# A change to a kernel

A Trainium2 kernel in raw Bass. Each change is traced through the code before it is run; then its result is given, and at the end why.

## The inputs

From the reference program:

~~~python
D_MODEL = 1024
BATCH = 1
SEQ = 1024
DEPTH = 1
D_MIX = D_MODEL
HEAD_DIM = 64
W_CONV = D_MIX // 4
W_SGU = D_MIX // 4
W_LRU = D_MIX // 2
H_CONV = W_CONV // HEAD_DIM
H_SGU = W_SGU // HEAD_DIM
H_LRU = W_LRU // HEAD_DIM
D_IN = 3 * W_CONV + 2 * W_SGU + 2 * W_LRU
CONV_A_WIDTH = 3
CONV_C_WIDTH = 4
CHUNK = 128
RGLRU_C = 8.0
N_EXPERTS = 32
TOP_K = 4
D_FF_EXPERT = D_MODEL
SWIGLU_LIMIT = 7.0
SWIGLU_ALPHA = 1.702
MOE_BLOCK = 128
N_MOD = 6
EPS = 1e-6
kernel_name = 'hybrid_conv_sgu_rglru_moe_adaln'
_drawn_inputs = setup_inputs
def setup_inputs(seed: int = 0) -> dict:
    key = jax.random.key(seed)
    ks = jax.random.split(key, 32)
    def nrm(k, shape, scale):
        return scale * jax.random.normal(k, shape, jnp.float32)
    u = jax.random.uniform(ks[16], (DEPTH, W_LRU), jnp.float32, minval=0.9, maxval=0.999)
    a0 = u ** (1.0 / RGLRU_C)
    rglru_lambda = jnp.log(a0) - jnp.log1p(-a0)
    return {
        'x': nrm(ks[0], (BATCH, SEQ, D_MODEL), 1.0),
        'c': nrm(ks[1], (BATCH, D_MODEL), 1.0),
        'norm1_g': 1.0 + nrm(ks[2], (DEPTH, D_MODEL), 0.02),
        'norm2_g': 1.0 + nrm(ks[3], (DEPTH, D_MODEL), 0.02),
        'w_ada': nrm(ks[4], (DEPTH, D_MODEL, N_MOD * D_MODEL), 0.2 * D_MODEL ** -0.5),
        'b_ada': nrm(ks[5], (DEPTH, N_MOD * D_MODEL), 0.02),
        'w_in': nrm(ks[6], (DEPTH, D_MODEL, D_IN), D_MODEL ** -0.5),
        'conv_a_w': nrm(ks[7], (DEPTH, CONV_A_WIDTH, W_CONV), CONV_A_WIDTH ** -0.5),
        'sgu_w': nrm(ks[8], (DEPTH, H_SGU, CHUNK, CHUNK), CHUNK ** -0.5),
        'sgu_b': 1.0 + nrm(ks[9], (DEPTH, H_SGU, CHUNK), 0.1),
        'sgu_ln_g': 1.0 + nrm(ks[10], (DEPTH, W_SGU), 0.02),
        'sgu_ln_b': nrm(ks[11], (DEPTH, W_SGU), 0.02),
        'conv_c_w': nrm(ks[12], (DEPTH, CONV_C_WIDTH, W_LRU), CONV_C_WIDTH ** -0.5),
        'conv_c_b': nrm(ks[13], (DEPTH, W_LRU), 0.02),
        'rglru_gate_w': nrm(ks[14], (DEPTH, 2, H_LRU, HEAD_DIM, HEAD_DIM), HEAD_DIM ** -0.5),
        'rglru_gate_b': nrm(ks[15], (DEPTH, 2, H_LRU, HEAD_DIM), 0.02),
        'rglru_lambda': rglru_lambda,
        'mix_norm_g': 1.0 + nrm(ks[17], (DEPTH, D_MIX), 0.02),
        'w_out': nrm(ks[18], (DEPTH, D_MIX, D_MODEL), D_MIX ** -0.5),
        'router_w': nrm(ks[19], (DEPTH, D_MODEL, N_EXPERTS), D_MODEL ** -0.5),
        'router_b': nrm(ks[20], (DEPTH, N_EXPERTS), 0.01),
        'expert_w1': nrm(ks[21], (DEPTH, N_EXPERTS, D_MODEL, 2 * D_FF_EXPERT), D_MODEL ** -0.5),
        'expert_b1': nrm(ks[22], (DEPTH, N_EXPERTS, 2 * D_FF_EXPERT), 0.01),
        'expert_w2': nrm(ks[23], (DEPTH, N_EXPERTS, D_FF_EXPERT, D_MODEL), D_FF_EXPERT ** -0.5),
        'expert_b2': nrm(ks[24], (DEPTH, N_EXPERTS, D_MODEL), 0.01),
        'final_norm_g': 1.0 + nrm(ks[25], (D_MODEL,), 0.02),
    }
def setup_inputs(seed=0):
    import zlib
    import numpy as np
    out = dict(_drawn_inputs(seed))
    spreads = {}
    factors = {'norm1_g': 7.444,
     'norm2_g': 5.266,
     'sgu_b': 5.975,
     'sgu_ln_g': 30.708,
     'sgu_ln_b': 33.997,
     'conv_c_b': 3.699,
     'rglru_gate_b': 8.0,
     'mix_norm_g': 8.0,
     'router_b': 7.367,
     'expert_b1': 25.751,
     'expert_b2': 64.0,
     'final_norm_g': 7.87}
    for name, (base, spread) in spreads.items():
        noise = np.random.default_rng([zlib.crc32(name.encode()), seed]).standard_normal(out[name].shape)
        drawn = base * np.exp(spread * noise) if base else spread * noise
        out[name] = __import__('jax').numpy.asarray(drawn.astype(out[name].dtype))
    for name, factor in factors.items():
        out[name] = (out[name] * factor).astype(out[name].dtype)
    return out
~~~

## The kernel

This version passes the check below. Parts that the changes do not touch are left out, as marked.

~~~python
import concourse.bass as bass
from concourse import mybir
from contextlib import ExitStack
P = 128
BANK = 512
def decoder_kernel(nc, x, c, norm1_g, norm2_g, w_ada, b_ada, w_in, conv_a_w, sgu_w, sgu_b, sgu_ln_g,
                   sgu_ln_b, conv_c_w, conv_c_b, gate_w, gate_b, lam, mix_g, w_out, router_w,
                   router_b, w1, b1, w2, b2, final_g, out):
    f32, f32r, bf16 = mybir.dt.float32, mybir.dt.float32r, mybir.dt.bfloat16
    i32, u32 = mybir.dt.int32, mybir.dt.uint32
    ALU, ACT, AX = mybir.AluOpType, mybir.ActivationFunctionType, mybir.AxisListType
    ds = bass.ds
    SEQ, D = x.shape[1], x.shape[2]
    TT, KT = SEQ // P, D // P
    E = router_w.shape[2]
    TOPK = 4
    FF = w2.shape[2]
    WC = conv_a_w.shape[2]
    WL = conv_c_w.shape[2]
    LJ, CJ = WL // P, WC // P
    NMOD = 6
    EPS = 1e-6
    LIMIT, ALPHA = 7.0, 1.702
    GELU_C, GELU_A = 0.7978845608028654, 0.044715
    PASS = 2 * P
    NPASS = E + SEQ * TOPK // PASS
    NBLK = 2 * (NPASS + 1)
    KU = KT // 2
    UNIT = KU * BANK
    PADROW = SEQ
    mod_d = nc.dram_tensor("mod_d", (NMOD * D,), f32, kind="Internal").ap()
# ... lines 32 to 37 left out
    pass_d = nc.dram_tensor("pass_d", (P, 2), i32, kind="Internal").ap()
    xf = x[0]
    outf = out[0]
    ctx = ExitStack()
    with ctx:
        def sb(name, shape, dt, where=ctx):
            return where.enter_context(nc.sbuf_tensor(name, shape, dt))
        def sem(name):
            return ctx.enter_context(nc.semaphore(name))
        rawA = sb("rawA", [P, 3, UNIT], f32)
        whi = sb("whi", [P, 3, KU, BANK], f32r)
        wlo = sb("wlo", [P, 3, KU, BANK], f32r)
# ... lines 50 to 56 stand in the diff
        wcur = sb("wcur", [P, 2], f32)
        xpad = sb("xpad", [P, 2], f32)
        mhalf = sb("mhalf", [P, TT], f32)
        front = ExitStack()
        hTh = sb("hTh", [P, KT, SEQ], f32r, front)
        hTl = sb("hTl", [P, KT, SEQ], f32r, front)
        yT = sb("yT", [P, KT, SEQ], f32, front)
        T = sb("T", [P, 5, SEQ], f32, front)
        ones = sb("ones", [P, P], f32, front)
        ccol = sb("ccol", [P, KT], f32, front)
# ... lines 67 to 69 left out
        lamc = sb("lamc", [P, LJ], f32, front)
        sp = sb("sp", [P, 6, LJ], f32, front)
        cw = sb("cw", [P, 4, LJ], f32, front)
        cb = sb("cb", [P, LJ], f32, front)
        caw = sb("caw", [P, 3, CJ], f32, front)
# ... lines 75 to 81 stand in the diff
        mv = sb("mv", [P, TT, 2], f32, front)
        ssq = sb("ssq", [P, KT, TT], f32, front)
        rg = sb("rg", [P, 3, TT], f32, front)
        modrow = sb("modrow", [1, 2, BANK], f32, front)
# ... lines 86 to 132 left out
        Wd = T[:, 2, 0:TT * E].rearrange("p (t e) -> p t e", e=E)
# ... lines 134 to 140 stand in the diff
        whi3 = sb("whi3", [P, KU, BANK], f32r, held)
        wlo3 = sb("wlo3", [P, KU, BANK], f32r, held)
# ... lines 143 to 154 left out
        last = ExitStack()
# ... lines 156 to 163 left out
        bk = [ctx.enter_context(nc.psum_tensor(f"bank{i}", [P, BANK], f32)) for i in range(8)]
# ... lines 165 to 180 stand in the diff
        s_h = sem("s_h")
        s_tp = sem("s_tp")
        s_thi = sem("s_thi")
        s_tlo = sem("s_tlo")
        s_hi = sem("s_hi")
        s_z = sem("s_z")
        s_ze = sem("s_ze")
        s_par = sem("s_par")
        s_lng = sem("s_lng")
        s_sgt = sem("s_sgt")
        s_sgc = sem("s_sgc")
        s_sa = sem("s_sa")
        s_sd = sem("s_sd")
        s_sp = sem("s_sp")
        s_sm = sem("s_sm")
# ... lines 196 to 211 left out
        s_x1 = [sem("s_x10"), sem("s_x11")]
# ... lines 213 to 272 left out
        f_a = sem("f_a")
# ... lines 274 to 280 stand in the diff
        TERMS = 9
# ... lines 282 to 296 stand in the diff
                return [(3 * WC, 2 * WC)]
            base = 3 * WC + 2 * WC
            if m[0] == "L":
                return [(base + WL + 2 * P * m[1], 2 * P), (base + 2 * P * m[1], 2 * P)]
            return [(WC * a + P * m[1], P) for a in range(3)]
        def raw_count(u):
# ... lines 303 to 311 stand in the diff
                groups += [(i, "tok", t) for t in range(TT)]
            elif m[0] == "L":
# ... lines 314 to 318 left out
        HS = SEQ // 2
# ... lines 320 to 344 left out
        def _(eng):
            small = 0
            def load(dst, src):
                nonlocal small
                eng.dma_start(dst, src).then_inc(s_small, 16)
                small += 16
# ... lines 351 to 357 stand in the diff
                    for s0, wd in columns(n):
                        src = w_in[0].rearrange("(k p) n -> p k n", p=P)[:, KU * h:KU * h + KU, s0:s0 + wd]
                        eng.dma_start(dst[:, :, at:at + wd], src).then_inc(s_raw[u % 3], 16)
                        at += wd
                else:
# ... lines 363 to 370 stand in the diff
                    load(gateW[64 * d:64 * d + 64, g, :, 64 * d:64 * d + 64],
# ... lines 372 to 377 left out
            load(cb[:, :], conv_c_b[0].rearrange("(j p) -> p j", p=P))
            for k in range(3):
# ... lines 380 to 411 stand in the diff
                for t in range(TT):
# ... lines 413 to 436 left out
            def w_unit(e, v):
                dst = (rawA if v % 6 < 3 else rawB)[:, v % 3, :].rearrange("p (k n) -> p k n", n=BANK)
                if v < 8:
                    ch, h = v // 2, v % 2
                    col = (ch % 2) * FF + (ch // 2) * BANK
                    w = w1[0, ds(e, 1)]
                else:
                    ch, h = (v - 8) % 2, (v - 8) // 2
                    col = ch * BANK
                    w = w2[0, ds(e, 1)]
                src = w.rearrange("a (k p) n -> p (a k) n", p=P)[:, KU * h:KU * h + KU, col:col + BANK]
                eng.dma_start(dst, src).then_inc(e_raw[v % 6], 16)
            def b1_chunk(e, ch):
# ... lines 450 to 456 stand in the diff
            for ch in range(2):
# ... lines 458 to 466 left out
            eng.dma_start(b2s, b2[0]).then_inc(s_b2, 16)
# ... lines 468 to 474 stand in the diff
                          slot_d.rearrange("(p b) c -> p b c", p=P)).then_inc(s_tab, 16)
# ... lines 476 to 510 left out
        def _(pool):
            pool.memset(ident[:, :], 0.0).then_inc(s_const, 1)
            pool.memset(ones[:, :], 1.0).then_inc(s_const, 1)
            pool.memset(mhalf[:, :], -0.5).then_inc(s_const, 1)
# ... lines 515 to 529 stand in the diff
            pool.wait_ge(s_h0, TT)
            power(rs[:, :], mv[:, :, 1], 1.0, s_sp, 0, TT)
# ... lines 532 to 627 left out
        def _(act):
# ... lines 629 to 631 left out
            def hi_unit(i):
# ... lines 633 to 640 left out
                A(whi[:, i % 3].rearrange("p k n -> p (k n)"), rawA[:, u % 3, :], ACT.Copy).then_inc(s_hi, 1)
# ... lines 642 to 651 stand in the diff
                for what in POINTS[point]:
                    if what != "a":
# ... lines 654 to 695 stand in the diff
            Y = T[:, 0:2, :].rearrange("p a (t n) -> p (a t) n", n=WC)
            act.wait_ge(s_sd, 4 * N_S + 3 * TT + 2 + 4)
# ... lines 698 to 705 left out
            for j in range(LJ):
# ... lines 707 to 716 left out
                act.wait_ge(s_ze, q0 + 2)
                act.wait_ge(s_small, SMALL)
# ... lines 719 to 726 stand in the diff
                for h in range(2):
                    A(T[:, 0, half(h)], bk[4 + h][:, :], ACT.Tanh, scale=0.5, bias=gateBh[:, 0, j:j + 1]).then_inc(s_la, 1)
# ... lines 729 to 888 left out
            for t in range(TT):
# ... lines 890 to 892 left out
                A(fsq[:, :], fx[:, t % 3, :], ACT.Square, accum_out=fss[:, t:t + 1]).then_inc(f_a, 1)
        @block.vector
        def _(dve):
# ... lines 896 to 962 stand in the diff
                ins.then_inc(s_par, 1)
                par += 1
                dve.wait_ge(s_par, par)
# ... lines 966 to 974 left out
            plink(V.tensor_scalar(sp[:, 5, :], lamc[:, :], -1.0, 0.0, ALU.mult, ALU.max))
            plink(V.scalar_tensor_tensor(sp[:, 5, :], sp[:, 4, :], 2.0, sp[:, 5, :], ALU.mult, ALU.add))
# ... lines 977 to 1049 stand in the diff
                def link(ins):
                    nonlocal ld
                    ins.then_inc(s_ld, 1)
# ... lines 1053 to 1055 left out
                dve.wait_ge(s_la, la + 1)
# ... lines 1057 to 1064 stand in the diff
                link(V.tensor_scalar(T[:, 1, :], T[:, 0, :], 1.0, None, ALU.add))
# ... lines 1066 to 1109 left out
            for i in range(2 * TT):
# ... lines 1111 to 1125 left out
                if i >= 2:
                    dve.wait_ge(s_x1[i % 2], 16 * (i // 2))
# ... lines 1128 to 1134 stand in the diff
            def logits(t):
# ... lines 1136 to 1319 left out
        def _(pe):
            mm = nc.tensor.matmul
            tok_at = lambda t: slice(P * t, P * t + P)
            half = lambda h: slice(HS * h, HS * h + HS)
            sums = 0
            ada_unit = [u for u, o in enumerate(order) if o[0] == "ada" and o[2] == 1]
            split_unit = [u for u, o in enumerate(order) if o[0] != "ada"]
            def stream(point):
# ... lines 1328 to 1337 stand in the diff
                for i, ((ah, al), (bh, bl)) in enumerate(pairs):
                    mm(dst, ah, bh, start=i == 0, stop=False)
# ... lines 1340 to 1368 stand in the diff
                    pairs = [((hTh[:, k, tok_at(b)], hTl[:, k, tok_at(b)]), (wh(k), wl(k))) for k in range(KT)]
                else:
                    c0 = slice(P * a, P * a + P)
# ... lines 1372 to 1381 stand in the diff
            pe.wait_ge(s_sd, 4 * N_S + 3 * TT + 2)
            pe.wait_ge(s_sgc, 2)
            V_ = yT[:, 2 * CJ + 2:2 * CJ + 4, :].rearrange("p a (t n) -> p (a t) n", n=WC)
            for h in range(4):
                mm(bk[4 + h][:, :], sgW[:, h, :], V_[:, :, 64 * h:64 * h + 64], start=True, stop=True).then_inc(s_sm, 1)
            Y = T[:, 0:2, :].rearrange("p a (t n) -> p (a t) n", n=WC)
# ... lines 1388 to 1405 left out
            def squares(tile):
                for t in range(TT):
                    last = mm(bk[4][:, t:t + 1], T[:, tile, tok_at(t)], ones[:, 0:1], start=True, stop=True)
                last.then_inc(s_ls, 1)
            q = TT + 3
            for j in range(LJ):
                q0 = first_group[1] + 4 * j
                while q < q0 + 4:
# ... lines 1414 to 1421 stand in the diff
                pe.wait_ge(s_la, N_LA * j + 10)
                squares(3)
            for j in range(CJ):
                q0 = first_group[1 + LJ // 2 + j]
                while q < min(q0 + 9, len(groups)):
                    group(q)
                    q += 1
                pe.wait_ge(s_ca, N_CA * j + 2)
# ... lines 1430 to 1436 stand in the diff
                        pe.wait_ge(s_yl, KT)
                        pe.wait_ge(s_ze, len(groups))
# ... lines 1439 to 1575 left out
def kernel(**inputs):
# ... lines 1577 to 1582 left out
    for name in _INS:
        a = _np.ascontiguousarray(inputs[name])
        arrays[f"in_{name}_dram"] = a
        args.append(nc.dram_tensor(f"in_{name}_dram", a.shape, _mybir.dt.from_np(a.dtype), kind="ExternalInput").ap())
    for i, (shape, dtype) in enumerate(_OUTS):
        dt = _mybir.dt.from_np(_np.dtype(dtype))
        args.append(nc.dram_tensor(f"out_{i}_dram", shape, dt, kind="ExternalOutput").ap())
# ... lines 1590 to 1593 left out
~~~

## The check

Each version is built for the chip and then run in the instruction-level simulator with its race detector on. The run must end, and the outputs must be finite and agree with the reference within bounds. A version can fail by a data race, a semaphore race, a deadlock, NaN or inf, wrong values, a read of memory that it has not written, or a refusal by the build. The simulator fills memory that was never written with NaN and refuses most reads of bytes that still belong to an earlier tile. The race detector takes semaphore waits and drains, with what follows from them, as order. Queue order serves between TensorE's matmuls and transposes, except in the row-tile case below; on another engine it does not order a compute instruction's write after an earlier compute instruction's read, whatever the distance. It also counts as data races, when nothing orders them, two engines on one PSUM bank and 32-partition quadrant, reads included; two matmuls from different row tiles of one tiling mode into one bank and quadrant; and two Pool instructions in which different Q7 cores both read or both write the same 16 partitions, the cores being counted from each operand's start partition. A wait on an engine's compute instruction covers its earlier compute instructions. Most reads of SBUF or PSUM bytes last written under another tensor's name are refused, padding included.

## Change 1, to the kernel above

~~~diff
--- before.py
+++ after.py
@@ -50,7 +50,7 @@
         ident = sb("ident", [P, P], f32)
         idx_tab = sb("idx_tab", [P, NBLK], u32)
         wgt_tab = sb("wgt_tab", [P, NBLK], f32)
-        pass_tab = sb("pass_tab", [1, 2 * P], i32)
+        pass_tab = sb("pass_tab", [1, NBLK], i32)
         tiny = sb("tiny", [P, 3], f32)
         idx_g = sb("idx_g", [P, 2], u32)
         idx_s = sb("idx_s", [P, 2], u32)
@@ -75,7 +75,8 @@
         mixg = sb("mixg", [P, KT], f32, front)
         sgW = sb("sgW", [P, 4, P], f32, front)
         sgB = sb("sgB", [P, 4], f32, front)
-        acc = sb("acc", [P, BANK], f32, front)
+        acc = sb("acc", [P, 2, BANK], f32, front)
+        brows = sb("brows", [NMOD * D // BANK, BANK], f32, front)
         ss = sb("ss", [P, TT], f32, front)
         rs = sb("rs", [P, TT], f32, front)
         bnst = sb("bnst", [P, TT, 6], f32, front)
@@ -134,7 +135,10 @@
         init_tab = T[:, 2, 512:512 + 2 * NBLK].bitcast(i32).rearrange("p (b c) -> p b c", c=2)
         b2s = T[0:E, 0, :]
         stage = T[:, 4, :].rearrange("p (a n) -> p a n", a=2)
-        lng = T[:, 4, 0:2 * WC].rearrange("p (a n) -> p a n", a=2)
+        lng = yT[:, 2, 0:2 * WC].rearrange("p (a n) -> p a n", a=2)
+        x_slot = lambda t: T[:, 0, :] if t == 4 else yT[:, (4 + t if t < 4 else t - 1), :]
+        Z_AT = (T[:, 1, :], T[:, 0, :], T[:, 2, :], T[:, 1, :])
+        W_AT = (yT[:, 3, :], T[:, 4, :], T[:, 3, :], yT[:, 3, :])
         front.close()
         held = ExitStack()
         rawB = sb("rawB", [P, 3, UNIT], f32, held)
@@ -165,16 +169,17 @@
         s_const = sem("s_const")
         s_small = sem("s_small")
         s_raw = [sem(f"s_raw{i}") for i in range(3)]
+        s_ccol = sem("s_ccol")
+        s_brows = sem("s_brows")
         s_used = sem("s_used")
+        s_usede = sem("s_usede")
         s_adap = sem("s_adap")
         s_adam = sem("s_adam")
         s_adac = sem("s_adac")
-        s_adab = sem("s_adab")
         s_adad = [sem("s_adad0"), sem("s_adad1")]
-        s_brow = [sem("s_brow0"), sem("s_brow1")]
         s_bc = sem("s_bc")
         s_A = sem("s_A")
-        s_x = [sem("s_x0"), sem("s_x1")]
+        s_x = [sem(f"s_x{i}") for i in range(5)]
         s_sq = sem("s_sq")
         s_rp = sem("s_rp")
         s_h0 = sem("s_h0")
@@ -274,7 +279,7 @@
         f_p = sem("f_p")
         f_o = [sem(f"f_o{i}") for i in range(3)]
         e_end = sem("e_end")
-        SMALL = 16 * 19
+        SMALL = 16 * 18
         N_S, N_LD, N_LA, N_CD, N_CA = 5, 14, 11, 4, 3
         R_MASK, R_WD, R_RANK, R_SLOT, R_PASS = 7, 12, 24, 33, 44
         POOL_UNITS = (5, 10)
@@ -282,15 +287,22 @@
         PAR_DONE = 2 + 5 + (TERMS - 1) + 5
         ZEROED = 3
         MIX = ["S"] + [("L", j) for j in range(LJ // 2)] + [("C", j) for j in range(CJ)]
-        order = [("ada", n, h) for n in range(4) for h in range(2)]
-        rest = [("ada", n, h) for n in range(4, NMOD * D // BANK) for h in range(2)]
-        for i, m in enumerate(MIX):
-            order += [("mix", i, h) for h in range(2)]
-            order += rest[4 * i:4 * i + 4] if i + 1 < len(MIX) else rest[4 * i:]
+        ada = lambda a, b: [("ada", n, h) for n in range(a, b) for h in range(2)]
+        mix = lambda i: [("mix", i, h) for h in range(2)]
+        order = ada(0, 3) + mix(0) + ada(3, 6) + mix(1) + ada(6, 9) + mix(2) + ada(9, NMOD * D // BANK)
+        for i in range(3, len(MIX)):
+            order += mix(i)
         order += [("out", n, h) for n in range(2) for h in range(2)]
         split = [u for u in order if u[0] != "ada"]
         NF = len(order)
         ADA = [n for k, n, h in order if k == "ada" and h == 0]
+        NOW = 4
+        on_pe = lambda i: i % 2 == 1 or i >= NOW
+        freed = []
+        for k, n, h in order:
+            on = s_usede if k == "ada" and on_pe(n) else s_used
+            freed.append((on, 1 + sum(f[0] is on for f in freed)))
+        USED = sum(f[0] is s_used for f in freed)
         def columns(i):
             m = MIX[i]
             if m == "S":
@@ -303,9 +315,9 @@
             return 16 * sum(dmas(order[v]) for v in range(u % 3, u + 1, 3))
         def dmas(unit):
             return len(columns(unit[1])) if unit[0] == "mix" else 1
-        POINTS = {"start": ["a"] * 4 + [0, 1], "h": ["a"] * 2 + [2], "gating": [3],
-                  "mixing": ["a"] * 2 + [4], "lru1": [5] + ["a"] * 2 + [6], "lru3": [7] + ["a"] * 2 + [8],
-                  "conv0": [9, 10], "conv1": [11, 12], "out0": [13]}
+        POINTS = {"start": ["a"] * 3 + [0, 1] + ["a"], "h": [2], "gating": [3], "mixing": ["a"] * 2,
+                  "lru0": ["a"] * 2 + [4], "lru1": ["a", 5], "lru2": ["a"] * 2, "lru3": ["a", 6, 7],
+                  "conv0": [8, 9, 10], "conv1": [11, 12], "out0": [13]}
         groups = []
         for i, m in enumerate(MIX):
             if m == "S":
@@ -351,7 +363,7 @@
             def unit(u):
                 kind, n, h = order[u]
                 if u >= 3:
-                    eng.wait_ge(s_used, u - 2)
+                    eng.wait_ge(*freed[u - 3])
                 dst = rawA[:, u % 3, :].rearrange("p (k n) -> p k n", n=BANK)
                 if kind == "mix":
                     at = 0
@@ -363,8 +375,22 @@
                     w = (w_ada if kind == "ada" else w_out)[0].rearrange("(k p) n -> p k n", p=P)
                     eng.dma_start(dst, w[:, KU * h:KU * h + KU, BANK * n:BANK * n + BANK])\
                        .then_inc(s_raw[u % 3], 16)
-            load(ccol[:, :], c[0].rearrange("(k p) -> p k", p=P))
+            def x_tile(t):
+                if t >= 5:
+                    eng.wait_ge(s_h0, t - 4)
+                    eng.wait_ge(s_sq, t - 4)
+                eng.dma_start(x_slot(t), xf[P * t:P * t + P, :]).then_inc(s_x[t % 5], 16)
+            eng.dma_start(ccol[:, :], c[0].rearrange("(k p) -> p k", p=P)).then_inc(s_ccol, 16)
             for u in range(3):
+                unit(u)
+            eng.dma_start(brows[:, :], b_ada[0].rearrange("(i n) -> i n", n=BANK)).then_inc(s_brows, 16)
+            x_tile(0)
+            x_tile(1)
+            for u in range(3, 6):
+                unit(u)
+                x_tile(u - 1)
+            eng.dma_start(yT[:, 2, :], norm1_g[0:1, :].to_broadcast([P, D])).then_inc(s_bc, 16)
+            for u in range(6, 10):
                 unit(u)
             for d in range(2):
                 for g in range(2):
@@ -380,32 +406,19 @@
                 load(caw[:, k, :], conv_a_w[0, k].rearrange("(j p) -> p j", p=P))
             load(mixg[:, :], mix_g[0].rearrange("(j p) -> p j", p=P))
             load(sgB[:, :], sgu_b[0].rearrange("h t -> t h"))
-            load(yT[:, 3, 0:4 * P].rearrange("p (h s) -> p h s", s=P), sgu_w[0].rearrange("h t s -> t h s"))
+            load(sgW[:, :, :], sgu_w[0].rearrange("h t s -> t h s"))
             assert small == SMALL
-            for u in range(3, 8):
+            for t in range(5, TT):
+                x_tile(t)
+            eng.wait_ge(s_A, 1)
+            eng.dma_start(lng[:, 0, :], sgu_ln_g[0:1, :].to_broadcast([P, WC])).then_inc(s_lng, 16)
+            eng.dma_start(lng[:, 1, :], sgu_ln_b[0:1, :].to_broadcast([P, WC])).then_inc(s_lng, 16)
+            for u in range(10, NF):
                 unit(u)
-            eng.wait_ge(s_adad[0], 32)
-            eng.wait_ge(s_adad[1], 32)
-            eng.dma_start(yT[:, 0, :], mod_d[0:D].rearrange("(a n) -> a n", a=1).to_broadcast([P, D]))\
-               .then_inc(s_bc, 16)
-            eng.dma_start(yT[:, 1, :], mod_d[D:2 * D].rearrange("(a n) -> a n", a=1).to_broadcast([P, D]))\
-               .then_inc(s_bc, 16)
-            eng.dma_start(yT[:, 2, :], norm1_g[0:1, :].to_broadcast([P, D])).then_inc(s_bc, 16)
-            for u in range(8, NF):
-                unit(u)
-                if u == 10:
-                    for t in range(TT):
-                        if t >= 2:
-                            eng.wait_ge(s_h0, t - 1)
-                            eng.wait_ge(s_sq, t - 1)
-                        eng.dma_start(T[:, t % 2, :], xf[P * t:P * t + P, :]).then_inc(s_x[t % 2], 16)
-                    eng.wait_ge(s_sq, TT)
-                    eng.dma_start(lng[:, 0, :], sgu_ln_g[0:1, :].to_broadcast([P, WC])).then_inc(s_lng, 16)
-                    eng.dma_start(lng[:, 1, :], sgu_ln_b[0:1, :].to_broadcast([P, WC])).then_inc(s_lng, 16)
             eng.wait_ge(s_yl, KT)
             eng.wait_ge(s_ls, LJ + CJ)
-            eng.wait_ge(s_adad[0], 16 * (NMOD * D // BANK // 2))
-            eng.wait_ge(s_adad[1], 16 * (NMOD * D // BANK // 2))
+            for i in range(2):
+                eng.wait_ge(s_adad[i], 16 * ((len(ADA) - NOW) // 2))
             eng.dma_start(T[:, 4, :], mod_d[2 * D:3 * D].rearrange("(a n) -> a n", a=1).to_broadcast([P, D]))\
                .then_inc(s_bc2, 16)
             for n in range(2):
@@ -450,7 +463,7 @@
                 col = (ch % 2) * FF + (ch // 2) * BANK
                 eng.dma_start(b1s[:, ch % 2, :], b1[0, ds(e, 1), col:col + BANK].to_broadcast([P, BANK]))\
                    .then_inc(e_b1[ch % 2], 16)
-            eng.wait_ge(s_used, NF)
+            eng.wait_ge(s_used, USED)
             eng.wait_ge(s_o, 6 * TT)
             for v in range(6):
                 w_unit(0, v)
@@ -468,7 +481,7 @@
             eng.wait_ge(s_r, R_PASS)
             eng.dma_start(pass_d, pcoli).then_inc(s_pt, 16)
             eng.wait_ge(s_pt, 16)
-            eng.dma_start(pass_tab[0:1, :], pass_d.rearrange("p c -> (p c)").rearrange("(a n) -> a n", a=1))\
+            eng.dma_start(pass_tab[0:1, :], pass_d[0:NPASS + 1, :].rearrange("p c -> (p c)").rearrange("(a n) -> a n", a=1))\
                .then_inc(s_ptl, 16)
             eng.wait_ge(s_scat, 16 * TT * TOPK)
             eng.dma_start(T[:, 3, 0:2 * NBLK].bitcast(i32).rearrange("p (b c) -> p b c", c=2),
@@ -515,15 +528,17 @@
             pool.wait_ge(s_const, 3)
             pool.affine_select(out=ident[:, :], in_=ident[:, :], compare_op=ALU.not_equal, fill=1.0,
                                base=0, pattern=[[-1, P]], channel_multiplier=1).then_inc(s_const, 1)
-            pool.wait_ge(s_small, SMALL)
-            sg = yT[:, 3, 0:4 * P].rearrange("p (h s) -> p h s", s=P)
-            pool.affine_select(out=sg, in_=sg, compare_op=ALU.is_ge, fill=0.0, base=0,
-                               pattern=[[0, 4], [-1, P]], channel_multiplier=1).then_inc(s_const, 1)
             def power(dst, src, scale, done, step, n, e=1):
                 pool.tensor_scalar(dst, src, scale, EPS, ALU.mult, ALU.add).then_inc(done, 1)
                 pool.wait_ge(done, step + 1)
                 pool.tensor_tensor(dst, dst, mhalf[:, 0:n], ALU.pow).then_inc(done, 1)
-            for t in range(TT):
+            for t in range(5):
+                pool.wait_ge(s_sq, t + 1)
+                power(rs[:, t:t + 1], ss[:, t:t + 1], 1.0 / D, s_rp, 2 * t, 1)
+            pool.wait_ge(s_small, SMALL)
+            pool.affine_select(out=sgW[:, :, :], in_=sgW[:, :, :], compare_op=ALU.is_ge, fill=0.0, base=0,
+                               pattern=[[0, 4], [-1, P]], channel_multiplier=1).then_inc(s_const, 1)
+            for t in range(5, TT):
                 pool.wait_ge(s_sq, t + 1)
                 power(rs[:, t:t + 1], ss[:, t:t + 1], 1.0 / D, s_rp, 2 * t, 1)
             pool.wait_ge(s_sd, 4 * N_S + 2 * TT)
@@ -642,10 +657,6 @@
             def copy_group(q, dst):
                 act.wait_ge(s_z, q + 1)
                 A(dst, bk[q % 3][:, :], ACT.Copy).then_inc(s_ze, 1)
-            act.wait_ge(s_par, 2)
-            A(sp[:, 1, :], sp[:, 0, :], ACT.Exp, scale=-1.0).then_inc(s_sgc, 1)
-            act.wait_ge(s_sgt, 1)
-            A(sgW[:, :, :].rearrange("p h t -> p (h t)"), bk[7][:, :], ACT.Copy).then_inc(s_sgc, 1)
             rows = 0
             def stream(point):
                 nonlocal rows
@@ -654,42 +665,63 @@
                         hi_unit(what)
                         continue
                     i, rows = rows, rows + 1
-                    col = slice(BANK * ADA[i], BANK * ADA[i] + BANK)
-                    if i >= 1:
-                        act.wait_ge(s_adad[(i - 1) % 2], 16 * ((i - 1) // 2 + 1))
-                    act.dma_start(modrow[0:1, 1, :], b_ada[0:1, col]).then_inc(s_brow[i % 2], 16)
                     act.wait_ge(s_adam, i + 1)
-                    A(modrow[0:1, 0, :], bk[3][0:1, :], ACT.Copy).then_inc(s_adac, 1)
-                    act.wait_ge(s_adab, i + 1)
-                    act.dma_start(mod_d[col].rearrange("(a n) -> a n", a=1), modrow[0:1, 0, :])\
-                       .then_inc(s_adad[i % 2], 16)
+                    if i < NOW:
+                        A(yT[:, i // 2, half(i % 2)], bk[3][:, :], ACT.Copy).then_inc(s_adac, 1)
+                        continue
+                    n = i - NOW
+                    if n >= 2:
+                        act.wait_ge(s_adad[n % 2], 16 * (n // 2))
+                    A(modrow[0:1, n % 2, :], bk[3][0:1, :], ACT.Copy).then_inc(s_adac, 1)
+                    act.wait_ge(s_adac, i + 1)
+                    act.dma_start(mod_d[BANK * ADA[i]:BANK * ADA[i] + BANK].rearrange("(a n) -> a n", a=1),
+                                  modrow[0:1, n % 2, :]).then_inc(s_adad[n % 2], 16)
+            def square(t):
+                act.wait_ge(s_x[t % 5], 16 * (t // 5 + 1))
+                if t:
+                    act.wait_ge(s_sq, t)
+                A(T[:, 4, :], x_slot(t), ACT.Square, accum_out=ss[:, t:t + 1]).then_inc(s_sq, 1)
+            for t in range(5):
+                square(t)
             stream("start")
-            for t in range(TT + 1):
-                if t < TT:
-                    act.wait_ge(s_x[t % 2], 16 * (t // 2 + 1))
-                    if t:
-                        act.wait_ge(s_sq, t)
-                    A(T[:, 4, :], T[:, t % 2, :], ACT.Square, accum_out=ss[:, t:t + 1]).then_inc(s_sq, 1)
-                if t >= 1:
+            act.wait_ge(s_par, 2)
+            A(sp[:, 1, :], sp[:, 0, :], ACT.Exp, scale=-1.0).then_inc(s_sgc, 1)
+            def z_token(t):
+                if t == 2:
+                    act.wait_ge(s_h0, 5)
+                    act.wait_ge(s_sq, 5)
+                if t == 4:
+                    act.wait_ge(s_tp, 2 * TT)
+                if t == 6:
+                    act.wait_ge(s_sd, N_S)
+                copy_group(t, Z_AT[t // 2][:, BANK * (t % 2):BANK * (t % 2) + BANK])
+            for t in range(TT + 2):
+                if 1 <= t <= TT:
                     for h in range(2):
                         q = 2 * (t - 1) + h
                         act.wait_ge(s_tp, q + 1)
                         A(hTh[:, 4 * h:4 * h + 4, tok_at(t - 1)],
                           bk[4 + q % 4][:, :].rearrange("p (k s) -> p k s", s=P), ACT.Copy).then_inc(s_thi, 1)
+                if 5 <= t + 3 < TT:
+                    square(t + 3)
+                if 3 <= t < TT + 1:
+                    z_token(t - 3)
             stream("h")
             for b in range(TT // 2):
-                z, w = 2 * (b % 2), 2 * (b % 2) + 1
+                if b == 1:
+                    act.wait_ge(s_sq, TT)
+                if b == 2:
+                    act.wait_ge(s_tp, 2 * TT)
+                if b == 3:
+                    for t in (6, 7):
+                        z_token(t)
+                act.wait_ge(s_ze, 2 * b + 2)
+                A(W_AT[b], Z_AT[b], ACT.Square).then_inc(s_sa, 1)
                 if b == 0:
-                    act.wait_ge(s_h0, TT)
-                    act.wait_ge(s_tp, 2 * TT)
-                if b >= 2:
-                    act.wait_ge(s_sd, N_S * (b - 1))
-                for t in (2 * b, 2 * b + 1):
-                    copy_group(t, T[:, z, BANK * (t % 2):BANK * (t % 2) + BANK])
-                act.wait_ge(s_ze, 2 * b + 2)
-                A(T[:, w, :], T[:, z, :], ACT.Square).then_inc(s_sa, 1)
+                    act.wait_ge(s_sgt, 1)
+                    A(sgW[:, :, :].rearrange("p h t -> p (h t)"), bk[7][:, :], ACT.Copy).then_inc(s_sgc, 1)
                 act.wait_ge(s_sd, N_S * b + 2)
-                A(T[:, w, :], T[:, w, :], ACT.Tanh, scale=GELU_C).then_inc(s_sa, 1)
+                A(W_AT[b], W_AT[b], ACT.Tanh, scale=GELU_C).then_inc(s_sa, 1)
                 if b == 2:
                     stream("gating")
             stream("mixing")
@@ -719,8 +751,7 @@
                 if j:
                     act.wait_ge(s_lg, 2 * j)
                 A(T[:, 1, :], T[:, 0, :], ACT.Identity, scale=cw[:, 3, j:j + 1], bias=cb[:, j:j + 1]).then_inc(s_la, 1)
-                if j % 2:
-                    stream(f"lru{j}")
+                stream(f"lru{j}")
                 act.wait_ge(s_ld, N_LD * j + 3)
                 act.wait_ge(s_par, PAR_DONE)
                 act.wait_ge(s_lg, 2 * j + 1)
@@ -896,67 +927,119 @@
             V = nc.vector
             half = lambda h: slice(HS * h, HS * h + HS)
             tok_at = lambda t: slice(P * t, P * t + P)
-            used = 0
             lows = 0
+            sums = 0
             adap = 0
-            def lo_unit():
-                nonlocal used, lows
-                assert order[used][0] != "ada", order[used]
-                dve.wait_ge(s_hi, lows + 1)
-                V.tensor_tensor(wlo[:, lows % 3].rearrange("p k n -> p (k n)"), rawA[:, used % 3, :],
-                                whi[:, lows % 3].rearrange("p k n -> p (k n)").bitcast(f32),
-                                ALU.subtract).then_inc(s_used, 1)
-                used += 1
-                lows += 1
             def ada_sum(i):
-                nonlocal used, adap
-                if i == 0:
-                    dve.wait_ge(s_small, SMALL)
-                else:
-                    dve.wait_ge(s_adam, i)
+                nonlocal adap
+                dst = acc[:, i // 2, :]
                 for h in range(2):
-                    assert order[used] == ("ada", ADA[i], h), (order[used], i, h)
-                    dve.wait_ge(s_raw[used % 3], raw_count(used))
+                    u = order.index(("ada", ADA[i], h))
+                    dve.wait_ge(s_raw[u % 3], raw_count(u))
                     for k in range(KU):
-                        w = rawA[:, used % 3, BANK * k:BANK * k + BANK]
+                        w = rawA[:, u % 3, BANK * k:BANK * k + BANK]
                         ck = ccol[:, KU * h + k:KU * h + k + 1]
                         if h == 0 and k == 0:
-                            ins = V.tensor_scalar(acc[:, :], w, ck, None, ALU.mult)
+                            ins = V.tensor_scalar(dst, w, ck, None, ALU.mult)
                         else:
                             if k:
                                 dve.wait_ge(s_adap, adap)
                             else:
-                                dve.wait_ge(s_used, used)
-                            ins = V.scalar_tensor_tensor(acc[:, :], w, ck, acc[:, :], ALU.mult, ALU.add)
+                                dve.wait_ge(s_used, freed[u - 1][1])
+                            ins = V.scalar_tensor_tensor(dst, w, ck, dst, ALU.mult, ALU.add)
                         if k < KU - 1:
                             ins.then_inc(s_adap, 1)
                             adap += 1
                     ins.then_inc(s_used, 1)
-                    used += 1
-            def ada_bias(i):
-                dve.wait_ge(s_adac, i + 1)
-                dve.wait_ge(s_brow[i % 2], 16 * (i // 2 + 1))
-                V.tensor_tensor(modrow[0:1, 0, :], modrow[0:1, 0, :], modrow[0:1, 1, :], ALU.add).then_inc(s_adab, 1)
-            sums = 0
             def stream(point):
-                nonlocal sums
-                due = None
-                for what in POINTS[point] + [None]:
+                nonlocal lows, sums
+                for what in POINTS[point]:
                     if what == "a":
-                        ada_sum(sums)
-                    if due is not None:
-                        ada_bias(due)
-                        due = None
-                    if what == "a":
-                        due, sums = sums, sums + 1
-                    elif what is not None:
-                        assert what == lows
-                        lo_unit()
+                        if not on_pe(sums):
+                            ada_sum(sums)
+                        sums += 1
+                        continue
+                    assert what == lows
+                    dve.wait_ge(s_hi, lows + 1)
+                    V.tensor_tensor(wlo[:, lows % 3].rearrange("p k n -> p (k n)"), rawA[:, order.index(split[lows]) % 3, :],
+                                    whi[:, lows % 3].rearrange("p k n -> p (k n)").bitcast(f32),
+                                    ALU.subtract).then_inc(s_used, 1)
+                    lows += 1
             V.memset(gateW[0:64, :, :, 64:P], 0.0)
             V.memset(gateW[64:P, :, :, 0:64], 0.0).then_inc(s_par, 1)
-            dve.wait_ge(s_small, SMALL)
-            V.scalar_tensor_tensor(sp[:, 0, :], lamc[:, :], -1.0, lamc[:, :], ALU.mult, ALU.max).then_inc(s_par, 1)
+            dve.wait_ge(s_ccol, 16)
             stream("start")
+            dve.wait_ge(s_bc, 16)
+            dve.wait_ge(s_adac, NOW)
+            V.scalar_tensor_tensor(yT[:, 1, :], yT[:, 1, :], 1.0, yT[:, 2, :], ALU.add, ALU.mult).then_inc(s_A, 1)
+            dve.wait_ge(s_A, 1)
+            def h_low(t):
+                for h in range(2):
+                    q = 2 * t + h
+                    dve.wait_ge(s_thi, q + 1)
+                    V.tensor_tensor(hTl[:, 4 * h:4 * h + 4, tok_at(t)], bk[4 + q % 4][:, :].rearrange("p (k s) -> p k s", s=P),
+                                    hTh[:, 4 * h:4 * h + 4, tok_at(t)].bitcast(f32), ALU.subtract).then_inc(s_tlo, 1)
+            for t in range(TT):
+                dve.wait_ge(s_rp, 2 * t + 2)
+                dve.wait_ge(s_x[t % 5], 16 * (t // 5 + 1))
+                if t >= 2:
+                    dve.wait_ge(s_tp, 2 * (t - 2) + 2)
+                V.scalar_tensor_tensor(T[:, 2 + t % 2, :], x_slot(t), rs[:, t:t + 1], yT[:, 1, :],
+                                       ALU.mult, ALU.mult).then_inc(s_h0, 1)
+                dve.wait_ge(s_h0, t + 1)
+                V.tensor_tensor(T[:, 2 + t % 2, :], T[:, 2 + t % 2, :], yT[:, 0, :], ALU.add).then_inc(s_h, 1)
+                if t >= 1:
+                    h_low(t - 1)
+                if t == 3:
+                    dve.wait_ge(s_small, SMALL)
+                    V.scalar_tensor_tensor(sp[:, 0, :], lamc[:, :], -1.0, lamc[:, :], ALU.mult, ALU.max).then_inc(s_par, 1)
+            h_low(TT - 1)
+            stream("h")
+            U_ = yT[:, 2 * CJ:2 * CJ + 2, :].rearrange("p a (t n) -> p (a t) n", n=WC)
+            V_ = yT[:, 2 * CJ + 2:2 * CJ + 4, :].rearrange("p a (t n) -> p (a t) n", n=WC)
+            sd = 0
+            def slink(ins):
+                nonlocal sd
+                ins.then_inc(s_sd, 1)
+                sd += 1
+                dve.wait_ge(s_sd, sd)
+            for b in range(TT // 2):
+                z, w = Z_AT[b], W_AT[b]
+                dve.wait_ge(s_sa, 2 * b + 1)
+                slink(V.tensor_scalar(w, w, GELU_A, 1.0, ALU.mult, ALU.add))
+                slink(V.tensor_tensor(w, w, z, ALU.mult))
+                dve.wait_ge(s_sa, 2 * b + 2)
+                slink(V.scalar_tensor_tensor(w, w, 1.0, z, ALU.add, ALU.mult))
+                g = w.rearrange("p (t n) -> p t n", n=2 * WC)
+                slink(V.tensor_scalar(U_[:, 2 * b:2 * b + 2, :], g[:, :, 0:WC], 0.5, None, ALU.mult))
+                slink(V.tensor_scalar(V_[:, 2 * b:2 * b + 2, :], g[:, :, WC:2 * WC], 0.5, None, ALU.mult))
+                if b == 2:
+                    stream("gating")
+            stream("mixing")
+            for t in range(TT):
+                V.bn_stats(bnst[:, t, :], V_[:, t, :]).then_inc(s_sd, 1)
+            sd += TT
+            for t in range(TT):
+                dve.wait_ge(s_sd, sd)
+                V.bn_aggr(mv[:, t, :], bnst[:, t, :]).then_inc(s_sd, 1)
+            sd += TT
+            dve.wait_ge(s_sp, 2)
+            for t in range(TT):
+                V.tensor_scalar(V_[:, t, :], V_[:, t, :], mv[:, t, 0:1], rs[:, t:t + 1], ALU.subtract,
+                                ALU.mult).then_inc(s_sd, 1)
+            sd += TT
+            dve.wait_ge(s_sd, sd)
+            dve.wait_ge(s_lng, 32)
+            slink(V.tensor_tensor(V_, V_, lng[:, 0:1, :].to_broadcast([P, TT, WC]), ALU.mult))
+            slink(V.tensor_tensor(V_, V_, lng[:, 1:2, :].to_broadcast([P, TT, WC]), ALU.add))
+            assert sd == 4 * N_S + 3 * TT + 2
+            Y = T[:, 0:2, :].rearrange("p a (t n) -> p (a t) n", n=WC)
+            for h in range(4):
+                dve.wait_ge(s_sm, h + 1)
+                V.scalar_tensor_tensor(Y[:, :, 64 * h:64 * h + 64], bk[4 + h][:, :].rearrange("p (t n) -> p t n", n=64),
+                                       sgB[:, h:h + 1], U_[:, :, 64 * h:64 * h + 64], ALU.add,
+                                       ALU.mult).then_inc(s_sd, 1)
+            sd += 4
             par = 2
             def plink(ins):
                 nonlocal par
@@ -977,73 +1060,6 @@
             plink(V.tensor_scalar(sp[:, 5, :], sp[:, 5, :], 2.0, None, ALU.mult))
             plink(V.tensor_scalar(gateBh[:, :, :], gateB[:, :, :], 0.5, None, ALU.mult))
             assert par == PAR_DONE, par
-            dve.wait_ge(s_bc, 48)
-            V.scalar_tensor_tensor(yT[:, 1, :], yT[:, 1, :], 1.0, yT[:, 2, :], ALU.add, ALU.mult).then_inc(s_A, 1)
-            dve.wait_ge(s_A, 1)
-            def h_low(t):
-                for h in range(2):
-                    q = 2 * t + h
-                    dve.wait_ge(s_thi, q + 1)
-                    V.tensor_tensor(hTl[:, 4 * h:4 * h + 4, tok_at(t)], bk[4 + q % 4][:, :].rearrange("p (k s) -> p k s", s=P),
-                                    hTh[:, 4 * h:4 * h + 4, tok_at(t)].bitcast(f32), ALU.subtract).then_inc(s_tlo, 1)
-            for t in range(TT):
-                dve.wait_ge(s_rp, 2 * t + 2)
-                dve.wait_ge(s_x[t % 2], 16 * (t // 2 + 1))
-                if t >= 2:
-                    dve.wait_ge(s_tp, 2 * (t - 2) + 2)
-                V.scalar_tensor_tensor(T[:, 2 + t % 2, :], T[:, t % 2, :], rs[:, t:t + 1], yT[:, 1, :],
-                                       ALU.mult, ALU.mult).then_inc(s_h0, 1)
-                dve.wait_ge(s_h0, t + 1)
-                V.tensor_tensor(T[:, 2 + t % 2, :], T[:, 2 + t % 2, :], yT[:, 0, :], ALU.add).then_inc(s_h, 1)
-                if t >= 1:
-                    h_low(t - 1)
-            h_low(TT - 1)
-            stream("h")
-            U_ = yT[:, 2 * CJ:2 * CJ + 2, :].rearrange("p a (t n) -> p (a t) n", n=WC)
-            V_ = yT[:, 2 * CJ + 2:2 * CJ + 4, :].rearrange("p a (t n) -> p (a t) n", n=WC)
-            sd = 0
-            def slink(ins):
-                nonlocal sd
-                ins.then_inc(s_sd, 1)
-                sd += 1
-                dve.wait_ge(s_sd, sd)
-            for b in range(TT // 2):
-                z, w = 2 * (b % 2), 2 * (b % 2) + 1
-                dve.wait_ge(s_sa, 2 * b + 1)
-                slink(V.tensor_scalar(T[:, w, :], T[:, w, :], GELU_A, 1.0, ALU.mult, ALU.add))
-                slink(V.tensor_tensor(T[:, w, :], T[:, w, :], T[:, z, :], ALU.mult))
-                dve.wait_ge(s_sa, 2 * b + 2)
-                slink(V.scalar_tensor_tensor(T[:, w, :], T[:, w, :], 1.0, T[:, z, :], ALU.add, ALU.mult))
-                g = T[:, w, :].rearrange("p (t n) -> p t n", n=2 * WC)
-                slink(V.tensor_scalar(U_[:, 2 * b:2 * b + 2, :], g[:, :, 0:WC], 0.5, None, ALU.mult))
-                slink(V.tensor_scalar(V_[:, 2 * b:2 * b + 2, :], g[:, :, WC:2 * WC], 0.5, None, ALU.mult))
-                if b == 2:
-                    stream("gating")
-            stream("mixing")
-            for t in range(TT):
-                V.bn_stats(bnst[:, t, :], V_[:, t, :]).then_inc(s_sd, 1)
-            sd += TT
-            for t in range(TT):
-                dve.wait_ge(s_sd, sd)
-                V.bn_aggr(mv[:, t, :], bnst[:, t, :]).then_inc(s_sd, 1)
-            sd += TT
-            dve.wait_ge(s_sp, 2)
-            for t in range(TT):
-                V.tensor_scalar(V_[:, t, :], V_[:, t, :], mv[:, t, 0:1], rs[:, t:t + 1], ALU.subtract,
-                                ALU.mult).then_inc(s_sd, 1)
-            sd += TT
-            dve.wait_ge(s_sd, sd)
-            dve.wait_ge(s_lng, 32)
-            slink(V.tensor_tensor(V_, V_, lng[:, 0:1, :].to_broadcast([P, TT, WC]), ALU.mult))
-            slink(V.tensor_tensor(V_, V_, lng[:, 1:2, :].to_broadcast([P, TT, WC]), ALU.add))
-            assert sd == 4 * N_S + 3 * TT + 2
-            Y = T[:, 0:2, :].rearrange("p a (t n) -> p (a t) n", n=WC)
-            for h in range(4):
-                dve.wait_ge(s_sm, h + 1)
-                V.scalar_tensor_tensor(Y[:, :, 64 * h:64 * h + 64], bk[4 + h][:, :].rearrange("p (t n) -> p t n", n=64),
-                                       sgB[:, h:h + 1], U_[:, :, 64 * h:64 * h + 64], ALU.add,
-                                       ALU.mult).then_inc(s_sd, 1)
-            sd += 4
             N = SEQ
             for j in range(LJ):
                 ld = N_LD * j
@@ -1057,8 +1073,7 @@
                 for k in (1, 2, 3):
                     link(V.scalar_tensor_tensor(T[:, 1, k:N], T[:, 0, 0:N - k], cw[:, 3 - k, j:j + 1], T[:, 1, k:N],
                                                 ALU.mult, ALU.add))
-                if j % 2:
-                    stream(f"lru{j}")
+                stream(f"lru{j}")
                 dve.wait_ge(s_la, la + 6)
                 link(V.scalar_tensor_tensor(T[:, 2, :], T[:, 2, :], 1.0, T[:, 1, :], ALU.add, ALU.mult))
                 dve.wait_ge(s_lg, 2 * j + 2)
@@ -1128,7 +1143,7 @@
                 olink(V.tensor_tensor(T[:, i % 2, BANK:2 * BANK], tt, T[:, 2 + i % 2, 0:BANK], ALU.add))
                 if i == TT - 1:
                     stream("out0")
-            assert used == NF
+            assert lows == len(split)
             dve.wait_ge(s_bc2, 16 * 6)
             V.scalar_tensor_tensor(yT[:, 1, :], yT[:, 1, :], 1.0, yT[:, 2, :], ALU.add, ALU.mult).then_inc(s_A2, 1)
             dve.wait_ge(s_A2, 1)
@@ -1328,10 +1343,24 @@
                 nonlocal sums
                 for what in POINTS[point]:
                     if what == "a":
-                        pe.wait_ge(s_used, ada_unit[sums] + 1)
                         if sums:
                             pe.wait_ge(s_adac, sums)
-                        mm(bk[3][:, :], ones[:, :], acc[:, :], start=True, stop=True).then_inc(s_adam, 1)
+                        m = P if sums < NOW else 1
+                        n = ADA[sums]
+                        if on_pe(sums):
+                            for h in range(2):
+                                u = ada_unit[sums] + h - 1
+                                pe.wait_ge(s_raw[u % 3], raw_count(u))
+                                for k in range(KU):
+                                    ck = ccol[:, KU * h + k:KU * h + k + 1]
+                                    last = mm(bk[3][0:m, :], ck.to_broadcast([P, m]), rawA[:, u % 3, BANK * k:BANK * k + BANK],
+                                              start=h == 0 and k == 0, stop=False)
+                                last.then_inc(s_usede, 1)
+                        else:
+                            pe.wait_ge(*freed[ada_unit[sums]])
+                            mm(bk[3][0:m, :], ones[:, 0:m], acc[:, sums // 2, :], start=True, stop=False)
+                        mm(bk[3][0:m, :], ident[0:NMOD * D // BANK, n:n + 1].to_broadcast([NMOD * D // BANK, m]),
+                           brows[:, :], start=False, stop=True).then_inc(s_adam, 1)
                         sums += 1
             def three(dst, pairs):
                 last = None
@@ -1340,29 +1369,13 @@
                     mm(dst, ah, bl, start=False, stop=False)
                     last = mm(dst, al, bh, start=False, stop=i == len(pairs) - 1)
                 return last
-            pe.wait_ge(s_const, 5)
-            for h in range(4):
-                last = nc.tensor.transpose(bk[7][:, P * h:P * h + P], yT[:, 3, P * h:P * h + P], ident[:, :])
-            last.then_inc(s_sgt, 1)
-            stream("start")
-            pe.wait_ge(s_sgc, 2)
-            for t in range(TT):
-                pe.wait_ge(s_h, t + 1)
-                for hf in range(2):
-                    q = 2 * t + hf
-                    if q >= 4:
-                        pe.wait_ge(s_tlo, q - 3)
-                    for k in range(4):
-                        last = nc.tensor.transpose(bk[4 + q % 4][:, P * k:P * k + P],
-                                                   T[:, 2 + t % 2, P * (4 * hf + k):P * (4 * hf + k) + P], ident[:, :])
-                    last.then_inc(s_tp, 1)
             def group(q):
                 i, a, b = groups[q]
                 u = 2 * i
                 wh = lambda k: whi[:, (u + k // KU) % 3, k % KU]
                 wl = lambda k: wlo[:, (u + k // KU) % 3, k % KU]
                 if q == first_group[i]:
-                    pe.wait_ge(s_used, split_unit[u + 1] + 1)
+                    pe.wait_ge(*freed[split_unit[u + 1]])
                 if q >= 3:
                     pe.wait_ge(s_ze, q - 2)
                 if a == "tok":
@@ -1372,10 +1385,30 @@
                     pairs = [((wh(k)[:, c0], wl(k)[:, c0]), (hTh[:, k, half(b)], hTl[:, k, half(b)]))
                              for k in range(KT)]
                 three(bk[q % 3][:, :], pairs).then_inc(s_z, 1)
+            pe.wait_ge(s_const, 4)
+            pe.wait_ge(s_ccol, 16)
+            pe.wait_ge(s_brows, 16)
+            stream("start")
+            for t in range(TT + 1):
+                if t < TT:
+                    pe.wait_ge(s_h, t + 1)
+                    for hf in range(2):
+                        q = 2 * t + hf
+                        if q >= 4:
+                            pe.wait_ge(s_tlo, q - 3)
+                        for k in range(4):
+                            last = nc.tensor.transpose(bk[4 + q % 4][:, P * k:P * k + P],
+                                                       T[:, 2 + t % 2, P * (4 * hf + k):P * (4 * hf + k) + P], ident[:, :])
+                        last.then_inc(s_tp, 1)
+                if t >= 1:
+                    pe.wait_ge(s_tlo, 2 * t)
+                    group(t - 1)
+            pe.wait_ge(s_const, 5)
+            for h in range(4):
+                last = nc.tensor.transpose(bk[7][:, P * h:P * h + P], sgW[:, h, :], ident[:, :])
+            last.then_inc(s_sgt, 1)
             stream("h")
-            pe.wait_ge(s_tlo, 2 * TT)
-            for q in range(TT + 1):
-                group(q)
+            group(TT)
             stream("mixing")
             group(TT + 1)
             group(TT + 2)
@@ -1414,8 +1447,7 @@
                     group(q)
                     q += 1
                 gates(j)
-                if j % 2:
-                    stream(f"lru{j}")
+                stream(f"lru{j}")
                 while q < q0 + 7:
                     group(q)
                     q += 1
@@ -1430,7 +1462,7 @@
                 squares(4)
             for n in range(2):
                 u = 2 * (len(MIX) + n)
-                pe.wait_ge(s_used, split_unit[u + 1] + 1)
+                pe.wait_ge(*freed[split_unit[u + 1]])
                 for t in range(TT):
                     i = n * TT + t
                     if i == 0:
~~~

### Trace

1. Hunks in order.
   - `pass_tab` shrinks to `[1, NBLK]`; `acc` doubles; `brows` [12, 512] is new; `lng` moves to `yT[:, 2]`; `x_slot`, `Z_AT`, `W_AT` are views of T and yT.
   - Semaphores: `s_ccol`, `s_brows`, `s_usede` are added, `s_adab` and `s_brow` removed, `s_x` grows to five. `SMALL` becomes 16*18.
   - `order` and `POINTS` are rewritten, `freed` is added.
   - Sync queue: new load order. Pool: five powers come before the sgW mask. Act: squares first, `z_token` interleaved. Vector: ada sums only for n = 0 and 2. PE: ada products on PE, groups interleaved with transposes.

2. Shape of `pass_tab`. SEQ = 1024, TOPK 4, PASS 256: NPASS = 32 + 16 = 48, NBLK = 98. `pass_d[0:NPASS + 1, :]` is 49*2 = 98 values, which fits. Later readers are left out; 49 pairs fit the row.

3. Order. MIX = S, L0, L1, C0, C1. D_IN is 768+512+1024 = 2304. Units: u0-5 ada0-2, u6-7 mix0, u8-13 ada3-5, u14-15 mix1, u16-21 ada6-8, u22-23 mix2, u24-29 ada9-11, u30-31 mix3, u32-33 mix4, u34-37 out. NF = 38, split 14.
   - `on_pe`: n = 1, 3, 4 and up. Vector sums 0 and 2; `acc[:, i // 2]` gives slots 0 and 1.
   - `freed`: u0,u1 → s_used 1,2; u2,u3 → usede 1,2; u4,u5 → s_used 3,4; u6,u7 → 5,6; u8..u13 → usede 3..8; u14,15 → used 7,8; u16-21 → usede 9-14; u22,23 → used 9,10; u24-29 → usede 15-20; u30-37 → used 11-18. USED = 18.

4. POINTS order against `order`: start is a,a,a,0,1,a = ada0,1,2, split 0,1 (u6,7), ada3 (u8,9). "h" is split 2 (u14), which follows ada4,5 (u10-13). But "mixing" holds the two sums a,a = ada4,5, after "h". Does u14 load without u10-13 being consumed? Sync runs in order: u13 waits `freed[10]` = usede 5, from ada4's first half on PE in "mixing". So u14 waits for `freed[11]`, usede 6, also from "mixing". On Act and Vector, `stream("h")` waits for split 2, u14, before the gating loop. On PE, `stream("h")` has no "a" and passes, then `group(TT)` and `stream("mixing")`.

5. Can PE reach "mixing"? PE after the transposes: `wait_ge(s_const, 5)`, sgW transposes, `group(8)`. Group 8 is q = 8, the first group of mix 1 if S has TT groups: `groups += [(i, "tok", t) for t in range(TT)]`, so first_group[1] = 8. It waits `freed[split_unit[3]]`. `split_unit` lists non-ada units: 6,7,14,15,..., so index 3 is u15, s_used 8. That needs Vector's split 3, which is in "gating".

6. Question: does that close a cycle? u15 is issued after u10-14 on the sync queue. u13 waits `freed[10]` = (s_usede, 5), u14 waits `freed[11]` = (s_usede, 6). Those increments are ada4's: ada_unit for index 4 is the h = 1 unit, u11, whose halves are u10 and u11. ada4 is the fifth "a". In "start" the "a" entries number 3 + 1 = 4 (ada0-3). So ada4 comes in "mixing", which PE runs after `group(TT)`.7. Both remaining ways out are tested.
   - PE could pass `group(8)` without split 3 only if another line raised s_used. Printed s_used increments are the Vector sums of ada0 and ada2 (four) and one per split unit. After "start" that is 4 + 2 = 6; 8 needs splits 2 and 3.
   - Split 2 waits `s_hi` >= 3, Act's `hi_unit(2)`, which copies from `rawA[:, u % 3, :]` for u14. Its raw wait is in lines left out, but the slot is 14 % 3 = 2, still holding u11. The `s_hi` increment sits on that copy. Sync cannot issue u14 until usede 6, and is already stopped at u13 for usede 5.
   - s_usede after "start": ada1 gives 2, ada3 gives 4. Value 5 needs ada4 on PE.

   The chain is PE `group(8)` → Vector split 3 → Act u15 → sync u13 → PE ada4, which stands behind `group(8)` in PE's own stream. It is a cycle.

8. Does the run reach this point cleanly? "start": u3 waits used 1 (ada0 first half), u5 waits usede 1, u8 waits used 4, u9 waits used 5 (split 0). PE runs ada1 from raw, ada2 from acc slot 1 after `freed` 4, then ada3. Act copies bank 3 on each s_adam, and PE waits `s_adac` before the next write of that bank. `ccol`, `brows` and `ident` have waits before use (`s_ccol`, `s_brows`, `s_const` 4). This phase proceeds.

9. x tiles: slots yT4-7, T0, then yT4-6 again. `x_tile(5)` waits s_h0 1 and s_sq 1, so both readers of yT4 are done. `s_x[0]` counts 16 then 32, with separate semaphores per slot. The Square scratch `T[:, 4]` is rewritten after `s_sq` t. `yT[:, 2]` is replaced by `lng` only after s_A 1. These hold.

10. Transposes and token groups: is there an earlier hang? At Act t = 7, `z_token(4)` waits s_tp 16. PE's tile 7 needs tlo 12, from tile 5's copies, and s_h 8, which needs tp 12 and rs 7. square(7) runs at Act t = 4, and Pool's sgW mask waits only for small loads issued before u10. `group(5)` wants ze 3, available by then. So 16 arrives. `group(7)` wants ze 5, and t = 8 gives token 5, so ze reaches 6, enough for `group(8)`'s ze 6.

11. Bank 7: the sgW transposes follow `s_tlo` 16, so the last readers of bank 7 are done, and their own PE write is issued after `s_const` 5. Nothing is refused there.

12. Later points: "lru0" takes ada6, ada7, then split 4 (u22), which needs `freed[19]`, ada7's second half, so it agrees with `order`. Only mix 1 is out of step: `ada(3, 6)` puts ada4 and ada5 before it, while "mixing" consumes them after splits 2 and 3.

13. Weighing. No printed access up to the stall is unordered. The stall is certain on every schedule: sync at u13, Act and Vector in `stream("h")`, PE at `group(8)`. The forecast is that the run stops in a deadlock before any output is written.

Verdict before the run: it deadlocks (chance of passing: 3 in 100).

### Result

The version deadlocked.

~~~text
DeadlockException: Deadlock detected!
simulate(): machine quiescent with 14 timeline(s) still parked — deadlock:
  Core 0: ACT waits for SP, SP waits for PE, PE waits for ACT.
  The program has branches, so an instruction said to be still to come may never run.
  Core 0: ACT is stuck at I-983 (EventSemaphore, just before kernel.py:683): s_x4 (Sem120) is 0 and must be >= 16. SP I-67 (DMACopy, kernel.py:382) would add 16, but comes 1 instruction after I-66, where SP is stuck.
  Core 0: SP is stuck at I-66 (DMACopy, kernel.py:376): s_usede (Sem108) is 0 and must be >= 1. PE I-3246 (Matmult, kern
~~~

## Trying a fix

The message, cut after PE I-3246, shows ACT in `square(4)` at s_x4 16 and SP at s_usede 1. SP's `unit(5)` waits `freed[2]` before `x_tile(4)`. That increment is ada1 on PE, which waits s_adac 1 from ACT's `stream("start")`, behind all five squares. The loop `unit(u)`, `x_tile(u - 1)` sets it off; tile 4 must precede `unit(5)`. Two same slips hide behind it. ACT waits s_par 2 before its first s_thi, but DVE raises it at t = 3, after `h_low(0)` needs s_thi 1; the Exp belongs behind the copies. As steps 4 to 7 found, mix 1 also needs ada4 freed. Moving mix 1 behind ada3 in `order` fits all engines' existing points, whereas moving the sums would shift PE work.

~~~diff
--- before.py
+++ after.py
@@ -290,5 +290,5 @@
         ada = lambda a, b: [("ada", n, h) for n in range(a, b) for h in range(2)]
         mix = lambda i: [("mix", i, h) for h in range(2)]
-        order = ada(0, 3) + mix(0) + ada(3, 6) + mix(1) + ada(6, 9) + mix(2) + ada(9, NMOD * D // BANK)
+        order = ada(0, 3) + mix(0) + ada(3, 4) + mix(1) + ada(4, 9) + mix(2) + ada(9, NMOD * D // BANK)
         for i in range(3, len(MIX)):
             order += mix(i)
@@ -388,6 +388,6 @@
             x_tile(1)
             for u in range(3, 6):
+                x_tile(u - 1)
                 unit(u)
-                x_tile(u - 1)
             eng.dma_start(yT[:, 2, :], norm1_g[0:1, :].to_broadcast([P, D])).then_inc(s_bc, 16)
             for u in range(6, 10):
@@ -685,6 +685,4 @@
                 square(t)
             stream("start")
-            act.wait_ge(s_par, 2)
-            A(sp[:, 1, :], sp[:, 0, :], ACT.Exp, scale=-1.0).then_inc(s_sgc, 1)
             def z_token(t):
                 if t == 2:
@@ -707,4 +705,6 @@
                 if 3 <= t < TT + 1:
                     z_token(t - 3)
+            act.wait_ge(s_par, 2)
+            A(sp[:, 1, :], sp[:, 0, :], ACT.Exp, scale=-1.0).then_inc(s_sgc, 1)
             stream("h")
             for b in range(TT // 2):
~~~

Tiles 2 to 4 now depend only on ada0's sums on DVE, so the squares finish. The Exp waits where DVE has passed t = 3, and still precedes the sgW copy on s_sgc. Mix 1 becomes u10 and u11, freed by split 1 and ada3; ada4 and ada5 take u12 to u15. USED stays 18, since the new `order` holds the same units and `freed` is derived from `order`. The left-out waits in `hi_unit` and `gates`, and a race hidden by the hang, are the remaining risks. Chance of passing: 72 in 100.

The patched version passed the check.

The run confirms that the patch cures the fault; the version was not run on a chip. Unit loads 3 to 5 now queue behind one more x tile each, and the Exp runs later. No part of the change is given up. None of the three repairs was tested alone. "Tiles 2 to 4 now depend only on ada0's sums" is false for tile 2, which now goes out before `unit(3)` and needs no sum.

## Why change 1 failed

Each queue stops at its first unmet wait, and what stands behind it is not issued; the message shows this for SP. Before the change Vector summed every ada unit and the refill waits of SP's `unit` were all on s_used, which Vector raised; the second half of ada0 and the first half of ada1 were summed without anything from Act. Vector also raised s_par to 2 before its "start" sums. A chip would be harmed: the Trainium skill's page on debugging hangs names an unsatisfiable set of semaphore waits as a cause of a hang.

The trace in hindsight. The forecast was right, but by a wrong cause: the trace blamed PE's `group(8)`, a later cycle.
- **Step 8**, which decided wrongly: "This phase proceeds." It quoted "u5 waits usede 1" and PE's s_adac wait, but never set them against Act's five squares, which come before `stream("start")`.
- **Step 10**: "So 16 arrives." With only the cycle of the message opened, Act would stop at its s_par wait before its first s_thi, and Vector at `h_low(0)`, by the code (not run alone).
- **Step 13**: "sync at u13" and "PE at `group(8)`". SP stops at u5 and, by the code, PE at the s_adac wait before ada1. The same step's "Act and Vector in `stream("h")`" is false too: Act stops at `square(4)`, and by the code Vector stops in `stream("start")`, where the second half of ada2 waits for u5.

The cycle of steps 4 to 7 follows from the code (not run alone). The patched version lacks it, since its `order` reads `ada(3, 4) + mix(1) + ada(4, 9)`.

To carry over. When a load queue's refill is freed by a different engine, write out every queue's waits in program order from the first instruction, and check that no engine waits for a load or another increment that stands behind a wait which needs that engine's own later step. Having found one cycle, go on through the queues: an earlier one may stop the run first, and a repair has to open them all.
